# A change to a kernel

A Trainium2 kernel in raw Bass. Each change is traced through the code before it is run; then its result is given, and at the end why.

## The inputs

From the reference program:

~~~python
D_MODEL = 1024
BATCH = 1
SEQ = 1024
DEPTH = 2
CHUNK = 64
HEAD_DIM = 64
N_HEADS_A = 8
N_HEADS_B = 8
D_A = N_HEADS_A * HEAD_DIM
D_B = N_HEADS_B * HEAD_DIM
D_MIX = D_A + D_B
IN_COLS = 2 * D_A + 3 * D_B
GMLP_BLOCK = 128
ATT_LEFT_CHUNKS = 8
ATT_BAND = (ATT_LEFT_CHUNKS + 1) * CHUNK
REL_CLIP = 128
N_REL = 2 * REL_CLIP + 1
CONV_WIDTH = 31
D_CONV = D_MODEL
D_FF = ((-(-8 * D_MODEL // 3)) + 255) // 256 * 256
N_EVEN = (DEPTH + 1) // 2
N_ODD = DEPTH // 2
EPS = 1e-6
NEG_INF = -1e30
kernel_name = "hybrid_gmlp_relattn_conformerconv_encoder"
_drawn_inputs = setup_inputs
def setup_inputs(seed: int = 0) -> dict:
    key = jax.random.key(seed)
    ks = jax.random.split(key, 24)
    f32 = jnp.float32
    nrm = lambda k, shape, scale: jax.random.normal(k, shape, f32) * scale
    return {
        "x": nrm(ks[0], (BATCH, SEQ, D_MODEL), 1.0),
        "w_in": nrm(ks[1], (N_EVEN, D_MODEL, IN_COLS), D_MODEL ** -0.5),
        "w_out": nrm(ks[2], (N_EVEN, D_MIX, D_MODEL), D_MIX ** -0.5),
        "a_ln_g": 1.0 + nrm(ks[3], (N_EVEN, D_A), 0.05),
        "a_ln_b": nrm(ks[4], (N_EVEN, D_A), 0.02),
        "a_ws": nrm(ks[5], (N_EVEN, N_HEADS_A, GMLP_BLOCK, GMLP_BLOCK), GMLP_BLOCK ** -0.5),
        "a_bs": 1.0 + nrm(ks[6], (N_EVEN, N_HEADS_A, GMLP_BLOCK), 0.1),
        "b_rel": nrm(ks[7], (N_EVEN, N_HEADS_B, N_REL), 0.2),
        "c_w1": nrm(ks[8], (N_ODD, D_MODEL, 2 * D_CONV), D_MODEL ** -0.5),
        "c_b1": nrm(ks[9], (N_ODD, 2 * D_CONV), 0.02),
        "c_dw": nrm(ks[10], (N_ODD, CONV_WIDTH, D_CONV), CONV_WIDTH ** -0.5),
        "c_bdw": nrm(ks[11], (N_ODD, D_CONV), 0.02),
        "c_ln_g": 1.0 + nrm(ks[12], (N_ODD, D_CONV), 0.05),
        "c_ln_b": nrm(ks[13], (N_ODD, D_CONV), 0.02),
        "c_w2": nrm(ks[14], (N_ODD, D_CONV, D_MODEL), D_CONV ** -0.5),
        "c_b2": nrm(ks[15], (N_ODD, D_MODEL), 0.02),
        "g_mix": 1.0 + nrm(ks[16], (DEPTH, D_MODEL), 0.05),
        "g_ffn": 1.0 + nrm(ks[17], (DEPTH, D_MODEL), 0.05),
        "f_wg": nrm(ks[18], (DEPTH, D_MODEL, D_FF), D_MODEL ** -0.5),
        "f_wu": nrm(ks[19], (DEPTH, D_MODEL, D_FF), D_MODEL ** -0.5),
        "f_wd": nrm(ks[20], (DEPTH, D_FF, D_MODEL), D_FF ** -0.5),
        "g_final": 1.0 + nrm(ks[21], (D_MODEL,), 0.05),
    }
def setup_inputs(seed=0):
    import zlib
    import numpy as np
    out = dict(_drawn_inputs(seed))
    spreads = {}
    factors = {'a_ln_g': 2.973,
     'a_ln_b': 7.28,
     'b_rel': 4.524,
     'c_b1': 5.29,
     'c_bdw': 3.173,
     'c_ln_b': 6.085,
     'c_b2': 3.855,
     'c_ln_g': 2.754}
    for name, (base, spread) in spreads.items():
        noise = np.random.default_rng([zlib.crc32(name.encode()), seed]).standard_normal(out[name].shape)
        drawn = base * np.exp(spread * noise) if base else spread * noise
        out[name] = __import__('jax').numpy.asarray(drawn.astype(out[name].dtype))
    for name, factor in factors.items():
        out[name] = (out[name] * factor).astype(out[name].dtype)
    return out
~~~

## The kernel

This version passes the check below. Parts that the changes do not touch are left out, as marked.

~~~python
from contextlib import ExitStack
import concourse.bass as bass
from concourse import mybir
F32 = mybir.dt.float32
F32R = mybir.dt.float32r
ALU = mybir.AluOpType
ACT = mybir.ActivationFunctionType
AX = mybir.AxisListType
P = 128
T = 1024
D = 1024
NT = D // P
HALF = 512
HEADS = 8
HD = 64
D_FF = 2816
FT = D_FF // P
GROUPS = (8, 8, 6)
CONV_W = 31
PAD = CONV_W - 1
POOL_TAPS = (0, 8) + (10,) * (NT - 2)
EPS = 1e-6
NEG = -1e30
QUAD = 4
PAIR = 2
BAND = 640
SKEW = 256
EXT = 384
PROBS = 4
UNITS = 16
AHEAD = 4
FILL = (4, 4, 4, 4, 4, 4, 3, 3, 2) + (0,) * 7
HALF_ENDS = (1, 3, 5, 8)
DMA_RING = 1024
SBUF_FREE = DMA_RING + 128
IN_CHUNKS = 20
PRE_CHUNKS = 14
COLS = {}
# ... lines 39 to 43 left out
N_COLS = _at
def build(nc, x, w_in, w_out, w_ws, b_bs, ln_g, ln_b, rel_ext, rel_far, per_channel, w_c1, w_c2, w_gu, w_dn, out):
    ctx = ExitStack()
    with ctx:
        K = 1024
        X0, PH, PL, RAW, WH, WL, RS, CON, ARENA = (SBUF_FREE + n for n in (
            0, 32 * K, 64 * K, 96 * K, 112 * K, 120 * K, 128 * K, 132 * K, 132 * K + 3328))
        QH, QL, TMP = ARENA, ARENA + 32 * K, ARENA + 64 * K
        def at(name, shape, offset, dt=F32):
            return nc.alloc_sbuf_tensor_at(name, shape, dt, offset=offset)
        xt = at("xt", [P, NT, T], X0)
# ... lines 55 to 61 left out
        rstd = at("rstd", [P, T], RS)
        chan = at("chan", [P, N_COLS], CON)
        ones = at("ones", [P, P], CON + 1536)
        ident = at("ident", [P, P], CON + 2048)
        small = at("small", [P, 64], CON + 2560)
        eps = small[:, 0:1]
# ... lines 68 to 86 left out
        probs = at("probs", [P, PROBS, BAND], TMP + 10 * K)
        sumsq = at("sumsq", [P, T], TMP + 10 * K)
        square = at("square", [P, T], TMP + 14 * K)
        gate = at("gate", [P, T], TMP)
        up = at("up", [P, T], TMP + 4 * K)
        act = at("act", [P, T], TMP + 18 * K)
        z_pad = [at(f"z_pad{n}", [P, T + PAD], PH + 4352 * n) for n in range(2)]
        pool_sum = [at(f"pool_sum{n}", [P, T], PH + (9 + 4 * n) * K) for n in range(2)]
        scaled = [at(f"scaled{n}", [P, T], PH + (17 + 4 * n) * K) for n in range(3)]
        y = at("y", [P, NT, T], PL)
        centred_sq = at("centred_sq", [P, NT, T], PH)
        mean_b = rstd
        o_fin = at("o_fin", [P, NT, T], PH)
        ps = nc.alloc_psum_tensor("ps", [P, 8, HALF], F32)
        def pair(j):
            return ps[:, 2 * j:2 * j + 2, :].rearrange("p a n -> p (a n)")
        rel_rows = nc.dram_tensor("rel_rows", (P, HEADS * EXT), F32, kind="Internal").ap()
        def sem(name):
            return nc.alloc_semaphore(name)
        x_loaded = [sem(f"x_loaded{n}") for n in range(NT)]
        chan_loaded, tables_loaded, rel_spread, skew_loaded = sem("chan_loaded"), sem("tables_loaded"), sem("rel_spread"), sem("skew_loaded")
# ... lines 108 to 112 left out
        squared, sum_added = sem("squared"), sem("sum_added")
# ... lines 114 to 119 left out
        qk_fixed, v_fixed, skew_fixed, yb_taken = sem("qk_fixed"), sem("v_fixed"), sem("skew_fixed"), sem("yb_taken")
        half_done, half_taken = sem("half_done"), sem("half_taken")
        scores_done, near_biased, near_ready = sem("scores_done"), sem("near_biased"), sem("near_ready")
        shift_ready, exp_done, prob_step, probs_ready = sem("shift_ready"), sem("exp_done"), sem("prob_step"), sem("probs_ready")
        probs_turned, probs_t_ready, pv_done = sem("probs_turned"), sem("probs_t_ready"), sem("pv_done")
        yb_hi_ready, skew_masked, mask_set = sem("yb_hi_ready"), sem("skew_masked"), sem("mask_set")
        silu_done, product_ready, act_hi_ready, act_ready = sem("silu_done"), sem("product_ready"), sem("act_hi_ready"), sem("act_ready")
        sigmoid_done, tap_done, z_cleared = sem("sigmoid_done"), sem("tap_done"), sem("z_cleared")
        cln_sums, cln_centred, cln_added, cln_added_pool = sem("cln_sums"), sem("cln_centred"), sem("cln_added"), sem("cln_added_pool")
        cln_root, cln_scaled, cln_silu, cln_step = sem("cln_root"), sem("cln_scaled"), sem("cln_silu"), sem("cln_step")
        z_ready, tap_scaled, tap_folded = sem("z_ready"), sem("tap_scaled"), sem("tap_folded")
        s_hi_ready, s_ready = sem("s_hi_ready"), sem("s_ready")
        out_ready, out_stored = sem("out_ready"), sem("out_stored")
        def scaled_before(n):
            return 0 if type(n) is int and n < 2 else n * POOL_TAPS[2] + (POOL_TAPS[1] - 2 * POOL_TAPS[2])
        def folded_before(n):
            return 0 if type(n) is int and n < 2 else n * (POOL_TAPS[2] - 1) + (POOL_TAPS[1] - 1 - 2 * (POOL_TAPS[2] - 1))
        def taps_before(n):
            if type(n) is int and n < 2:
                return n * (CONV_W + 1)
            each = CONV_W - POOL_TAPS[2] + 1
            return n * each + (2 * (CONV_W + 1) - POOL_TAPS[1] - 2 * each)
        def conv_pairs(body, pe_like):
            body(0)
            with pe_like.Fori(1, NT // 2 - 1) as i:
                body(i)
            body(NT // 2 - 1)
        def keys(t):
            tiles = min(t + 1, 5)
            near = min(tiles, 2) * P
            return tiles, near, tiles * P - near
        START = 1
# ... lines 152 to 170 left out
        def _(sp):
            def load_pairs(c0, first, pairs, src):
                with sp.Fori(first, pairs) as r:
                    i = sp.snap(r)
                    for j in range(PAIR):
                        sp.wait_ge(w_lo_ready, i * PAIR + (c0 + j - 1))
                        s = src(i, j)
                        sp.dma_start(raw[:, j, 0:s.shape[-1]], s).then_inc(raw_loaded[j], 16)
            sp.dma_start(raw[:, 0, :], w_in[0]).then_inc(raw_loaded[0], 16)
            sp.dma_start(chan[:, :], per_channel).then_inc(chan_loaded, 16)
            for n in range(NT):
                sp.dma_start(xt[:, n, :], x[n]).then_inc(x_loaded[n], 16)
                if n == 3:
                    sp.dma_start(raw[:, 1, :], w_in[1]).then_inc(raw_loaded[1], 16)
            load_pairs(0, 1, 2, lambda i, j: w_in[i * PAIR + j])
            sp.dma_start(ws[:, :, :], w_ws.rearrange("j h i -> j h i")).then_inc(tables_loaded, 16)
            sp.dma_start(lng[:, :], bass.AP(tensor=ln_g.tensor, offset=0, ap=[[0, P], [1, 512]])).then_inc(tables_loaded, 16)
            sp.dma_start(lnb[:, :], bass.AP(tensor=ln_b.tensor, offset=0, ap=[[0, P], [1, 512]])).then_inc(tables_loaded, 16)
            for hh in range(2):
                sp.dma_start(bsb[64 * hh:64 * hh + 64, :, :],
                             bass.AP(tensor=b_bs.tensor, offset=hh * P, ap=[[0, HD], [2 * P, 4], [1, P]])).then_inc(tables_loaded, 16)
            sp.dma_start(far, bass.AP(tensor=rel_far.tensor, offset=0, ap=[[0, P], [1, HEADS]])).then_inc(tables_loaded, 16)
            sp.dma_start(rel_rows, bass.AP(tensor=rel_ext.tensor, offset=0, ap=[[0, P], [1, HEADS * EXT]])).then_inc(rel_spread, 16)
            load_pairs(0, 2, PRE_CHUNKS // PAIR, lambda i, j: w_in[i * PAIR + j])
            sp.wait_ge(rel_spread, 16)
            sp.wait_ge(gates_done, 4)
            sp.wait_ge(va_step, 24)
            sp.dma_start(skew[:, :, :], bass.AP(tensor=rel_rows.tensor, offset=P - 1, ap=[[HEADS * EXT - 1, P], [EXT, HEADS], [1, SKEW]])
                         ).then_inc(skew_loaded, 16)
            load_pairs(0, PRE_CHUNKS // PAIR, IN_CHUNKS // PAIR, lambda i, j: w_in[i * PAIR + j])
            load_pairs(c_out, 0, NT // PAIR, lambda i, j: w_out[i * PAIR + j])
            for layer in range(2):
                if layer == 1:
                    load_pairs(c_conv, 0, 2 * NT // PAIR, lambda i, j: w_c1[i * PAIR + j])
                    load_pairs(c_proj, 0, NT // PAIR, lambda i, j: w_c2[i * PAIR + j])
                for c_up, c_dn, g, f0 in ffn_at[layer]:
                    load_pairs(c_up, 0, 2 * g // PAIR, lambda i, j: w_gu[layer, i * PAIR + (2 * f0 + j)])
                    load_pairs(c_dn, 0, NT // PAIR, lambda i, j: w_dn[layer, i * PAIR + j, :, f0 * P:(f0 + g) * P])
            for n in range(NT):
                sp.wait_ge(out_ready, n + 1)
                sp.dma_start(out[n], o_fin[:, n, :]).then_inc(out_stored, 16)
            sp.wait_ge(out_stored, 16 * NT)
        @block.gpsimd
        def _(pool):
            pool.memset(ones[:, :], 1.0).then_inc(consts_set, 1)
            pool.memset(eps, EPS).then_inc(eps_set, 1)
            pool.memset(ident[:, :], 0.0).then_inc(ident_set, 1)
            pool.wait_ge(ident_set, 1)
            pool.affine_select(out=ident[:, :], in_=ident[:, :], compare_op=ALU.not_equal, fill=1.0, base=0,
                               pattern=[[-1, P]], channel_multiplier=1).then_inc(ident_set, 1)
            pool.memset(mask_row[:, 0:64], 0.0).then_inc(mask_set, 1)
            pool.memset(mask_row[:, 64:P], NEG).then_inc(mask_set, 1)
            def low(c, s):
                pool.wait_ge(w_hi_ready, c + 1)
                pool.tensor_tensor(w_lo[:, s, :], raw[:, s, :], w_hi[:, s, :].bitcast(F32), ALU.subtract).then_inc(w_lo_ready, 1)
            def split_low(first, last):
                with pool.Fori(first, last) as i:
                    for j in range(PAIR):
                        low(i * PAIR + j, j)
            split_low(0, (IN_CHUNKS + 2) // PAIR)
            for n in range(NT - 1):
                pool.wait_ge(mix_hi_ready, n + 1)
                y = au[:, 4 + n, :] if n < 4 else yb[:, n - 4, :]
                pool.tensor_tensor(p_lo[:, n, :], y, p_hi[:, n, :].bitcast(F32), ALU.subtract).then_inc(mix_ready, 1)
            split_low((IN_CHUNKS + 2) // PAIR, (c_conv + 6) // PAIR)
            def conv_sums(i):
                for e in range(2):
                    n = i * 2 + e
                    peeled = type(n) is int
                    taps = POOL_TAPS[n + 1 if peeled and n + 1 < NT else 2]
                    acc = pool_sum[(e + 1) % 2]
                    splits = not peeled or n + 2 < NT - 0 and n < NT - 2
                    for k in range(1, taps if not (peeled and n + 1 >= NT) else 0):
                        if splits and k in (taps // 3, 2 * taps // 3):
                            low(n * 2 + (c_conv + 6 + (0 if k == taps // 3 else 1)), 0 if k == taps // 3 else 1)
                        if k == 1:
                            pool.wait_ge(tap_scaled, scaled_before(n + 1) + 2)
                            pool.tensor_tensor(acc[:, :], scaled[0][:, :], scaled[1][:, :], ALU.add).then_inc(tap_folded, 1)
                        else:
                            pool.wait_ge(tap_folded, folded_before(n + 1) + (k - 1))
                            pool.wait_ge(tap_scaled, scaled_before(n + 1) + (k + 1))
                            pool.tensor_tensor(acc[:, :], acc[:, :], scaled[k % 3][:, :], ALU.add).then_inc(tap_folded, 1)
            conv_pairs(conv_sums, pool)
            for n in range(1, NT // 2):
                pool.wait_ge(cln_step, n + 1)
                if n > 1:
                    pool.wait_ge(cln_added_pool, n - 1)
                pool.tensor_tensor(centred_sq[:, 0, :], centred_sq[:, 0, :], centred_sq[:, n, :], ALU.add).then_inc(cln_added_pool, 1)
            split_low((c_conv + 18) // PAIR, chunks // PAIR)
        @block.tensor
        def _(pe):
            def product(j, k, m_hi, m_lo, tiles, bank, halves=(0, 1)):
                hi, lo = (w[:, j % 2, k * P:(k + 1) * P] for w in (w_hi, w_lo))
                for n, (w, m) in enumerate(((hi, m_hi), (hi, m_lo), (lo, m_hi))):
                    for half in halves:
                        last = pe.matmul(ps[:, bank(half), :], w, m[:, k, half * HALF:(half + 1) * HALF],
                                         start=(k == 0 and n == 0), stop=(k == tiles - 1 and n == 2))
                return last
            def chunk(c, j, m_hi, m_lo, tiles, ready=None, free=None):
                pe.wait_ge(w_lo_ready, c + 1)
                if type(c) is not int or c >= QUAD:
# ... lines 272 to 278 left out
                last.then_inc(gemm_done, 1)
            def quad(c, m_hi, m_lo, tiles, ready=None, free=None, stats=None):
                after = 1 if stats == 0 else 0
                for j in range(QUAD):
                    if j == 3 and stats is not None:
                        pe.wait_ge(root_ready, stats + 1)
                    chunk(c + j, j, m_hi, m_lo, tiles, ready if j == 0 else None, free(j) if free else None)
                    if j == after and stats is not None:
                        norm_stats(stats)
            def quads(c0, n, m_hi, m_lo, tiles, ready, stats=None):
                first = 0
                if stats is not None:
                    quad(c0, m_hi, m_lo, tiles, ready, stats=stats)
                    first = 1
                with pe.Fori(first, n) as i:
                    quad(i * QUAD + c0, m_hi, m_lo, tiles, ready)
            def norm_stats(k):
                pe.wait_ge(sum_added, 9 * (k + 1))
                for half in range(2):
                    last = pe.matmul(ps[:, 6 + half, :], ones[:, :], sumsq[:, half * HALF:(half + 1) * HALF], start=True, stop=True)
                last.then_inc(stats_done, 1)
            def h_of(k):
                return lambda t: (h_ready, NT * k + t + 1)
            pe.sem_inc(pv_done, START)
            pe.sem_inc(probs_turned, PROBS)
            pe.wait_ge(consts_set, 1)
            quads(0, 2, p_hi, p_lo, NT, h_of(0), stats=0)
            pe.wait_ge(ident_set, 2)
            pe.wait_ge(gelu_done, 4)
            pe.wait_ge(evacuated, 8)
            for b in range(8):
                for m in range(4):
                    last = pe.transpose(ps[:, b, m * P:(m + 1) * P], au[:, m, b * P:(b + 1) * P], ident[:, :])
# ... lines 312 to 355 left out
            def turn(m, u):
                pe.wait_ge(probs_ready, m * UNITS + (u + 1))
                pe.wait_ge(probs_t_ready, START + m * UNITS + u)
                for k in range(keys(u // 2)[0]):
                    last = pe.transpose(ps[:, 4 + k // 4, (k % 4) * P:(k % 4 + 1) * P], probs[:, u % PROBS, k * P:(k + 1) * P], ident[:, :])
                last.then_inc(probs_turned, 1)
# ... lines 362 to 410 left out
            for layer in range(2):
                if layer == 1:
                    def conv_chunk(c, j, ready=None):
                        pe.wait_ge(w_lo_ready, c + 1)
                        pe.wait_ge(evacuated, c - 1)
                        for k in range(NT):
                            if ready is not None:
                                pe.wait_ge(*ready(k))
                            last = product(j, k, q_hi, q_lo, NT, lambda half: 2 * j + half)
                        last.then_inc(gemm_done, 1)
                    def conv_total(n, first=False, last=False):
                        pe.wait_ge(tap_done, START + taps_before(n + 1))
                        for half in range(2):
                            step = pe.matmul(ps[:, half, :], ones[:, :], y[:, n, half * HALF:(half + 1) * HALF], start=first, stop=last)
                        if last:
                            step.then_inc(cln_sums, 1)
                    conv_chunk(c_conv, 0, h_of(2))
                    norm_stats(2)
# ... lines 429 to 431 left out
                    def conv_step(i):
                        for e in range(2):
                            n = i * 2 + e
                            peeled = type(n) is int
                            if not peeled or n + 2 < NT:
                                conv_chunk(n * 2 + (c_conv + 4), 0)
                            if not peeled or n + 2 < NT:
                                conv_chunk(n * 2 + (c_conv + 5), 1)
                    conv_pairs(conv_step, pe)
                    pe.wait_ge(evacuated, c_proj)
                    for n in range(NT):
                        conv_total(n, first=n == 0, last=n == NT - 1)
                    pe.wait_ge(cln_added_pool, NT // 2 - 1)
                    for n in (0, 4):
                        if n:
                            pe.wait_ge(cln_added, 3)
                        for half in range(2):
                            last = pe.matmul(ps[:, 2 + half, :], ones[:, :], centred_sq[:, n, half * HALF:(half + 1) * HALF],
                                             start=(n == 0), stop=(n == 4))
                    last.then_inc(cln_sums, 1)
                    pe.wait_ge(cln_root, 1)
                    quads(c_proj, 2, p_hi, p_lo, NT, lambda k: (s_ready, k + 1))
                done = FT * layer
                for n, (c_up, c_dn, g, f0) in enumerate(ffn_at[layer]):
                    norm = 1 + 2 * layer
                    quads(c_up, 2 * g // QUAD, q_hi, q_lo, NT, h_of(norm), stats=norm if n == 0 else None)
                    base = done + f0
                    quads(c_dn, 2, p_hi, p_lo, g, lambda k: (act_ready, START + base + k + 1))
            norm_stats(4)
        @block.scalar
        def _(se):
            def apart():
                se.wait_ge(eps_set, 1)
            def split_ahead(c, j, read=None):
                s = j % PAIR
                if type(c) is int and c + 2 >= chunks:
                    return
                q = c + (2 - s)
                se.wait_ge(raw_loaded[s], q * 8 + 16)
                if type(c) is not int or c >= 0:
                    se.wait_ge(*(read or (gemm_done, c + 1)))
                se.activation(w_hi[:, s, :], raw[:, s, :], ACT.Copy).then_inc(w_hi_ready, 1)
            def quads(c0, n, work=None, tail=False):
                def body(i, c):
                    for j in range(QUAD):
                        split_ahead(c + j, j)
                        if work is not None:
                            work(i, j, c + j)
                with se.Fori(0, n - 1 if tail else n) as i:
                    body(i, i * QUAD + c0)
                if tail:
                    body(n - 1, (n - 1) * QUAD + c0)
            def prepare(k, n, gain, hi, split=True, square_too=True):
                if not square_too:
                    se.activation(hi[:, n, :], xt[:, n, :], ACT.Copy, scale=gain).then_inc(h_hi_ready, 1)
                    return
                se.wait_ge(sum_added, n + (9 * k + 1))
                if type(n) is not int:
                    apart()
                if split:
                    se.activation(hi[:, n, :], xt[:, n, :], ACT.Copy, scale=gain).then_inc(h_hi_ready, 1)
                se.activation(square[:, :], xt[:, n, :], ACT.Square).then_inc(squared, 1)
            def root(k):
                se.wait_ge(stats_done, k + 1)
                se.activation(rstd[:, :], pair(3), ACT.Sqrt, bias=eps, scale=1.0 / D).then_inc(root_ready, 1)
            def gain(name, n):
                return chan[:, bass.ds(n + COLS[name], 1)]
            se.sem_inc(exp_done, START)
            se.sem_inc(probs_t_ready, START)
            split_ahead(-2, 0)
            se.wait_ge(chan_loaded, 16)
            for n in range(NT):
                se.wait_ge(x_loaded[n], 16)
                prepare(0, n, gain("g_mix", n), p_hi, square_too=False)
                if n == 3:
                    split_ahead(-1, 1)
            for n in range(NT):
                se.wait_ge(sum_added, n)
                se.activation((square, rstd)[n % 2][:, :], xt[:, n, :], ACT.Square).then_inc(squared, 1)
                if n == 4:
                    split_ahead(0, 0)
            se.wait_ge(sum_added, 9)
            se.wait_ge(eps_set, 1)
            root(0)
            split_ahead(1, 1)
            def gelu(i, j, c):
                se.wait_ge(evacuated, c + 1)
                tile = au[:, i * QUAD + j, :]
                apart()
                se.activation(tile, tile, ACT.Gelu_apprx_tanh).then_inc(gelu_done, 1)
            for j in range(QUAD):
                if j >= 2:
# ... lines 524 to 528 left out
            for b in range(8):
                se.wait_ge(va_turned, b + 1)
                se.activation(va_tok[:, b, :], ps[:, b, :], ACT.Copy).then_inc(va_copied, 1)
            se.wait_ge(ln_stats, 16)
            se.activation(small[:, 32:40], small[:, 16:32].rearrange("p (b s) -> p b s", s=2)[:, :, 1], ACT.Sqrt, bias=eps
# ... lines 534 to 537 left out
            for n, b in enumerate((4, 5, 6, 7, 0, 1, 2, 3)):
                se.wait_ge(vb_turned, n + 1)
                se.activation(vb_tok[:, b, :], ps[:, b, :], ACT.Copy).then_inc(vb_copied, 1)
            def exps(m, u):
                tiles, near, farther = keys(u // 2)
                s = 40 + 8 * (u % 2)
                se.wait_ge(probs_turned, m * UNITS + (u + 1))
                se.wait_ge(shift_ready, m * UNITS + (u + 1))
                se.activation(probs[:, u % PROBS, 0:tiles * P], pair(u % 2)[:, HALF - farther:HALF + near], ACT.Exp,
                              bias=small[:, s + 2:s + 3], accum_out=small[:, s + 3:s + 4]).then_inc(exp_done, 1)
            def copy_turned(m, u):
                n = keys(u // 2)[0] * P
                se.wait_ge(probs_turned, m * UNITS + (u + 1 + PROBS))
                se.wait_ge(pv_done, START + m * UNITS + u)
                se.activation(probs_t[:, 0:n], pair(2)[:, 0:n], ACT.Copy).then_inc(probs_t_ready, 1)
            def y_high(t):
                se.wait_ge(pv_done, START + 3 * UNITS + (2 * t + 2))
                se.activation(p_hi[:, 7, t * P:(t + 1) * P], ps[:, 6, 0:P], ACT.Copy).then_inc(yb_hi_ready, 1)
            def heads(m, final):
                for s in range(UNITS):
# ... lines 558 to 582 left out
            def down(k, name, hi):
                def work(i, j, c):
                    se.wait_ge(evacuated, c + 1)
                    n = i * QUAD + j
                    prepare(k, n, gain(name, n + (8 if name == "g_mix" or k == 3 else 0)), hi, split=k < 4)
                return work
            quads(c_out, 2, down(1, "g_ffn", q_hi))
            for layer in range(2):
                if layer == 1:
                    root(2)
                    def sigmoid(n):
                        se.wait_ge(evacuated, n * 2 + (c_conv + 2))
                        se.wait_ge(z_ready, START + n)
                        if type(n) is not int:
                            apart()
                        se.activation(act[:, :], up[:, :], ACT.Sigmoid, bias=gain("c_b1", n + 8)).then_inc(sigmoid_done, 1)
                    def scale_taps(n, first, last, taps):
                        for k in range(first, last):
# ... lines 601 to 613 left out
                            if k == 0:
                                se.activation(slot[:, :], z, ACT.Identity, scale=weight, bias=gain("c_bdw", n)).then_inc(tap_scaled, 1)
                            else:
                                se.activation(slot[:, :], z, ACT.Copy, scale=weight).then_inc(tap_scaled, 1)
                    split_ahead(c_conv, 0)
                    split_ahead(c_conv + 1, 1)
# ... lines 620 to 634 left out
                                scale_taps(n + 1, cuts[part], cuts[part + 1], taps)
                                if more and part < 2:
                                    split_ahead(n * 2 + (c_conv + 4 + part), part)
                            if more:
                                sigmoid(n + 2)
                    conv_pairs(conv_step, se)
                    for n in range(NT):
                        se.wait_ge(cln_centred, n + 1)
                        se.activation(centred_sq[:, n, :], y[:, n, :], ACT.Square).then_inc(cln_step, 1)
                    se.wait_ge(cln_sums, 2)
                    se.activation(mean_b[:, :], pair(1), ACT.Sqrt, bias=eps, scale=1.0 / D).then_inc(cln_root, 1)
                    for n in range(NT):
                        se.wait_ge(cln_scaled, n + 2)
                        buf = (gate, up)[n % 2]
                        se.activation(buf[:, :], buf[:, :], ACT.Silu, scale=gain("c_ln_g", n), bias=gain("c_ln_b", n)).then_inc(cln_silu, 1)
                        se.wait_ge(cln_silu, n + 1)
                        se.activation(p_hi[:, n, :], buf[:, :], ACT.Copy).then_inc(s_hi_ready, 1)
                    quads(c_proj, 2, down(3, "g_ffn", q_hi))
                norm = 1 + 2 * layer
                root(norm)
                for n, (c_up, c_dn, g, f0) in enumerate(ffn_at[layer]):
                    base = FT * layer + f0
                    def inner(i, j, c):
                        f = i * 2 + (base + j // 2)
                        if j % 2 == 0:
                            se.wait_ge(evacuated, c + 1)
                            se.wait_ge(product_ready, START + f)
                            se.activation(act[:, :], gate[:, :], ACT.Silu).then_inc(silu_done, 1)
                        else:
                            se.wait_ge(product_ready, START + f + 1)
                            apart()
                            se.activation(p_hi[:, i * 2 + j // 2, :], up[:, :], ACT.Copy).then_inc(act_hi_ready, 1)
                    quads(c_up, 2 * g // QUAD, inner)
                    last = n == len(GROUPS) - 1
                    work = down(2 + 2 * layer, "g_mix", q_hi) if last else None
                    quads(c_dn, 2, work, tail=last and layer == 1)
            root(4)
        @block.vector
        def _(ve):
            def evacuate(c, j, dst, factor=None):
                ve.wait_ge(gemm_done, c + 1)
                if factor is None:
                    ve.tensor_tensor(dst, pair(j), rstd[:, :], ALU.mult).then_inc(evacuated, 1)
                else:
                    ve.scalar_tensor_tensor(out=dst, in0=pair(j), scalar=factor, in1=rstd[:, :], op0=ALU.mult, op1=ALU.mult
                                            ).then_inc(evacuated, 1)
            def quads(c0, n, work):
                with ve.Fori(0, n) as i:
                    for j in range(QUAD):
                        work(i, j, i * QUAD + (c0 + j))
            def clear_sum(k):
                if k:
                    ve.wait_ge(stats_done, k)
                ve.memset(sumsq[:, :], 0.0).then_inc(sum_added, 1)
            def low_part(k, n, gain, hi, lo):
                ve.wait_ge(h_hi_ready, n + (NT * k + 1))
                ve.scalar_tensor_tensor(out=lo[:, n, :], in0=xt[:, n, :], scalar=gain, in1=hi[:, n, :].bitcast(F32),
                                        op0=ALU.mult, op1=ALU.subtract).then_inc(h_ready, 1)
            def add_square(k, n):
                ve.wait_ge(squared, n + (NT * k + 1))
                ve.wait_ge(sum_added, n + (9 * k + 1))
                added = rstd if k == 0 and n % 2 else square
                ve.tensor_tensor(sumsq[:, :], sumsq[:, :], added[:, :], ALU.add).then_inc(sum_added, 1)
            def invert(k):
                ve.wait_ge(root_ready, k + 1)
                ve.reciprocal(rstd[:, :], rstd[:, :]).then_inc(rstd_ready, 1)
                ve.wait_ge(rstd_ready, k + 1)
            def gain(name, n):
                return chan[:, bass.ds(n + COLS[name], 1)]
            for counted in (product_ready, act_ready, tap_done, z_ready):
                ve.sem_inc(counted, START)
            ve.sem_inc(yb_taken, START)
            ve.sem_inc(half_taken, START)
            ve.sem_inc(qk_fixed, 4)
            clear_sum(0)
            ve.wait_ge(chan_loaded, 16)
            for n in range(NT):
# ... lines 712 to 723 left out
            for b in range(8):
                ve.bn_aggr(small[:, 16 + 2 * b:18 + 2 * b], square[:, 6 * b:6 * b + 6]).then_inc(ln_stats, 1)
            ve.wait_ge(ln_root, 1)
            ve.reciprocal(small[:, 32:40], small[:, 32:40]).then_inc(ln_var_ready, 1)
            ve.wait_ge(ln_var_ready, 1)
            ve.wait_ge(ln_stats, 16)
            for b in range(8):
                ve.tensor_scalar(va_tok[:, b, :], va_tok[:, b, :], small[:, 16 + 2 * b:17 + 2 * b], small[:, 32 + b:33 + b],
                                 ALU.subtract, ALU.mult).then_inc(va_step, 1)
            ve.wait_ge(va_step, 8)
            for b in range(8):
                ve.tensor_tensor(va_tok[:, b, :], va_tok[:, b, :], lng[:, :], ALU.mult).then_inc(va_step, 1)
            ve.wait_ge(va_step, 16)
            for b in range(8):
# ... lines 738 to 740 left out
            for m in range(4):
# ... lines 742 to 747 left out
                ve.wait_ge(gelu_done, 8)
                ve.tensor_tensor(au[:, 4 + m, :], buf[:, :], au[:, 4 + m, :], ALU.mult).then_inc(ya_ready, 1)
            evacuate(12, 0, q_fix[:, :], float(HD) ** -0.5)
            ve.wait_ge(skew_loaded, 16)
# ... lines 752 to 775 left out
            def shift(m, u):
                s = 40 + 8 * (u % 2)
                ve.wait_ge(near_ready, m * UNITS + (u + 1))
                if u >= 4:
                    ve.tensor_scalar(small[:, s + 2:s + 3], small[:, s:s + 1], small[:, s + 1:s + 2], -1.0, ALU.max, ALU.mult
                                     ).then_inc(shift_ready, 1)
                else:
                    ve.tensor_scalar(small[:, s + 2:s + 3], small[:, s + 1:s + 2], -1.0, None, ALU.mult).then_inc(shift_ready, 1)
            def invert_sum(m, u):
                s = 40 + 8 * (u % 2)
                ve.wait_ge(exp_done, START + m * UNITS + (u + 1))
                ve.reciprocal(small[:, s + 4:s + 5], small[:, s + 3:s + 4]).then_inc(prob_step, 1)
            def normalise(m, u):
                s = 40 + 8 * (u % 2)
                n = keys(u // 2)[0] * P
                ve.wait_ge(prob_step, m * UNITS + (u + 1))
                ve.tensor_scalar(probs[:, u % PROBS, 0:n], probs[:, u % PROBS, 0:n], small[:, s + 4:s + 5], None, ALU.mult
                                 ).then_inc(probs_ready, 1)
# ... lines 794 to 804 left out
            def copy_v(m, first, last):
                ve.tensor_copy(v_fix[:, first:last, :], vb_tok[:, first:last, bass.ds(m * P, P)] if type(m) is not int else
                               vb_tok[:, first:last, m * P:(m + 1) * P]).then_inc(v_fixed, 1)
# ... lines 808 to 862 left out
            def down(k, name, bias=None):
                def work(i, j, c):
                    n = i * QUAD + j
                    ve.wait_ge(gemm_done, c + 1)
                    if bias is None:
                        ve.tensor_tensor(xt[:, n, :], pair(j), xt[:, n, :], ALU.add).then_inc(evacuated, 1)
                    else:
                        ve.scalar_tensor_tensor(out=xt[:, n, :], in0=pair(j), scalar=gain(bias, n), in1=xt[:, n, :],
                                                op0=ALU.add, op1=ALU.add).then_inc(evacuated, 1)
                    if k is not None:
                        ve.wait_ge(evacuated, c + 1)
                        if k < 4:
                            low_part(k, n, gain(name, n + (8 if name == "g_mix" or k == 3 else 0)), q_hi, q_lo)
                        add_square(k, n)
                return work
# ... lines 878 to 880 left out
            for layer in range(2):
                if layer == 1:
# ... lines 883 to 886 left out
                    def make_z(n, parity):
                        ve.wait_ge(sigmoid_done, n + 1)
                        ve.scalar_tensor_tensor(out=z_pad[parity][:, PAD:PAD + T], in0=gate[:, :], scalar=gain("c_b1", n), in1=act[:, :],
                                                op0=ALU.add, op1=ALU.mult).then_inc(z_ready, 1)
                    def take(n, j, again=True):
                        if j == 0 and (type(n) is not int or n > 0):
                            ve.wait_ge(z_ready, START + n)
                        evacuate(n * 2 + (c_conv + j), j, (gate, up)[j][:, :])
# ... lines 895 to 897 left out
                    def conv_step(i):
                        for e in range(2):
# ... lines 900 to 911 left out
                            for k in range(taps):
# ... lines 913 to 917 left out
                                if k == 0 and first:
                                    ve.tensor_scalar(total, taken, weight, gain("c_bdw", n), ALU.mult, ALU.add).then_inc(tap_done, 1)
                                elif k == 0:
                                    ve.wait_ge(tap_folded, folded_before(n + 1))
                                    ve.scalar_tensor_tensor(out=total, in0=taken, scalar=weight, in1=pool_sum[e][:, :], op0=ALU.mult,
                                                            op1=ALU.add).then_inc(tap_done, 1)
                                elif k == 1:
                                    ve.tensor_scalar(total, taken, weight, None, ALU.mult).then_inc(tap_done, 1)
                                else:
                                    leaves = k % 2 and k + 2 >= taps
# ... lines 928 to 936 left out
                    conv_pairs(conv_step, ve)
                    ve.wait_ge(cln_sums, 1)
                    for n in range(NT):
                        ve.scalar_tensor_tensor(out=y[:, n, :], in0=pair(0), scalar=-1.0 / D, in1=y[:, n, :], op0=ALU.mult, op1=ALU.add
                                                ).then_inc(cln_centred, 1)
                    for n, (into, tile) in enumerate(((4, 5), (6, 7), (4, 6))):
                        ve.wait_ge(cln_step, max(tile, into) + 1)
                        if n == 2:
                            ve.wait_ge(cln_added, 2)
                        ve.tensor_tensor(centred_sq[:, into, :], centred_sq[:, into, :], centred_sq[:, tile, :], ALU.add
                                         ).then_inc(cln_added, 1)
                    ve.wait_ge(cln_root, 1)
                    ve.reciprocal(mean_b[:, :], mean_b[:, :]).then_inc(cln_scaled, 1)
                    ve.wait_ge(cln_scaled, 1)
                    def conv_low(n):
                        ve.wait_ge(s_hi_ready, n + 1)
                        buf = (gate, up)[n % 2]
                        ve.tensor_tensor(p_lo[:, n, :], buf[:, :], p_hi[:, n, :].bitcast(F32), ALU.subtract).then_inc(s_ready, 1)
                    for n in range(NT):
                        if n >= 2:
                            conv_low(n - 2)
                            ve.wait_ge(s_ready, n - 1)
                        buf = (gate, up)[n % 2]
                        ve.tensor_tensor(buf[:, :], y[:, n, :], mean_b[:, :], ALU.mult).then_inc(cln_scaled, 1)
                    conv_low(NT - 2)
                    conv_low(NT - 1)
                    ve.wait_ge(cln_sums, 2)
                    clear_sum(3)
                    quads(c_proj, 2, down(3, "g_ffn", bias="c_b2"))
                norm = 1 + 2 * layer
                invert(norm)
                clear_sum(2 + 2 * layer)
                for n, (c_up, c_dn, g, f0) in enumerate(ffn_at[layer]):
                    base = FT * layer + f0
                    def inner(i, j, c):
                        f = i * 2 + (base + j // 2)
# ... lines 973 to 977 left out
                        ve.wait_ge(silu_done, f + 1)
                        ve.wait_ge(evacuated, c + 1)
                        ve.tensor_tensor(up[:, :], up[:, :], act[:, :], ALU.mult).then_inc(product_ready, 1)
                        ve.wait_ge(act_hi_ready, f + 1)
                        k = i * 2 + j // 2
                        ve.tensor_tensor(p_lo[:, k, :], up[:, :], p_hi[:, k, :].bitcast(F32), ALU.subtract).then_inc(act_ready, 1)
                    quads(c_up, 2 * g // QUAD, inner)
                    last = n == len(GROUPS) - 1
                    quads(c_dn, 2, down(2 + 2 * layer if last else None, "g_mix"))
            invert(4)
            for n in range(NT):
                ve.scalar_tensor_tensor(out=o_fin[:, n, :], in0=xt[:, n, :], scalar=gain("g_final", n), in1=rstd[:, :],
                                        op0=ALU.mult, op1=ALU.mult).then_inc(out_ready, 1)
def kernel(x, w_in, w_out, a_ln_g, a_ln_b, a_ws, a_bs, b_rel, c_w1, c_b1, c_dw, c_bdw, c_ln_g, c_ln_b, c_w2, c_b2,
           g_mix, g_ffn, f_wg, f_wu, f_wd, g_final):
    import numpy as np
    import concourse.bacc as bacc
    from concourse import mybir as mb
    from concourse.bass_utils import run_bass_kernel_spmd
    def by_chunk(w):
        w = np.asarray(w)
        k, n = w.shape
        return w.reshape(k // P, P, n // P, P).transpose(2, 1, 0, 3).reshape(n // P, P, k)
    def by_partition(v):
        v = np.asarray(v)
        return v.reshape(-1, P).T
    wi = by_chunk(w_in[0])
    order = [4, 5, 6, 7, 0, 1, 2, 3, 16, 17, 18, 19, 8, 12, 9, 13, 10, 14, 11, 15]
    c1 = by_chunk(c_w1[0])
    rel = np.asarray(b_rel)[0][:, ::-1]
    ext = np.concatenate([np.broadcast_to(rel[:, :1], (HEADS, P - 1)), rel[:, :EXT - P + 1]], axis=1)
    dw = np.asarray(c_dw)[0].T.reshape(NT, P, CONV_W).transpose(1, 0, 2).reshape(P, NT * CONV_W)
    arrays = {
        "x": np.asarray(x)[0].T.reshape(NT, P, T),
        "w_in": wi[order],
        "w_out": by_chunk(w_out[0]),
        "w_ws": np.asarray(a_ws)[0].transpose(2, 0, 1),
        "b_bs": np.asarray(a_bs)[0],
        "ln_g": np.asarray(a_ln_g),
        "ln_b": np.asarray(a_ln_b),
        "rel_ext": ext,
        "rel_far": rel[:, :1].reshape(1, HEADS),
        "per_channel": np.concatenate([by_partition(v) for v in (g_mix, g_ffn, g_final, c_b1, c_bdw, c_ln_g, c_ln_b, c_b2)] + [dw], axis=1),
        "w_c1": np.stack([c1[:NT], c1[NT:]], axis=1).reshape(2 * NT, P, D),
        "w_c2": by_chunk(c_w2[0]),
        "w_gu": np.stack([np.stack([by_chunk(f_wg[n]), by_chunk(f_wu[n])], axis=1).reshape(2 * FT, P, D) for n in range(2)]),
        "w_dn": np.stack([by_chunk(f_wd[n]) for n in range(2)]),
    }
    arrays = {k: np.ascontiguousarray(v) for k, v in arrays.items()}
    nc = bacc.Bacc("TRN2", target_bir_lowering=False, num_devices=1, dynamic_dma_scratch_size=DMA_RING)
    args = {k: nc.dram_tensor(f"in_{k}", v.shape, mb.dt.from_np(v.dtype), kind="ExternalInput").ap() for k, v in arrays.items()}
    args["out"] = nc.dram_tensor("out", (NT, P, T), mb.dt.float32, kind="ExternalOutput").ap()
    build(nc, **args)
    r = run_bass_kernel_spmd(nc, [{f"in_{k}": v for k, v in arrays.items()}], core_ids=[0])
    return np.ascontiguousarray(r.results[0]["out"].reshape(D, T).T).reshape(1, T, D)
~~~

## The check

Each version is built for the chip and then run in the instruction-level simulator with its race detector on. The run must end, and the outputs must be finite and agree with the reference within bounds. A version can fail by a data race, a semaphore race, a deadlock, NaN or inf, wrong values, a read of memory that it has not written, or a refusal by the build. The simulator fills memory that was never written with NaN and refuses most reads of bytes that still belong to an earlier tile. The race detector takes semaphore waits and drains, with what follows from them, as order. Queue order serves between TensorE's matmuls and transposes, except in the row-tile case below; on another engine it does not order a compute instruction's write after an earlier compute instruction's read, whatever the distance. It also counts as data races, when nothing orders them, two engines on one PSUM bank and 32-partition quadrant, reads included; two matmuls from different row tiles of one tiling mode into one bank and quadrant; and two Pool instructions in which different Q7 cores both read or both write the same 16 partitions, the cores being counted from each operand's start partition. A wait on an engine's compute instruction covers its earlier compute instructions. Most reads of SBUF or PSUM bytes last written under another tensor's name are refused, padding included.

## Change 1, to the kernel above

~~~diff
--- before.py
+++ after.py
@@ -93,9 +93,9 @@
         z_pad = [at(f"z_pad{n}", [P, T + PAD], PH + 4352 * n) for n in range(2)]
         pool_sum = [at(f"pool_sum{n}", [P, T], PH + (9 + 4 * n) * K) for n in range(2)]
         scaled = [at(f"scaled{n}", [P, T], PH + (17 + 4 * n) * K) for n in range(3)]
+        diagonals = at("diagonals", [P, 8, P], TMP + 14 * K)
         y = at("y", [P, NT, T], PL)
         centred_sq = at("centred_sq", [P, NT, T], PH)
-        mean_b = rstd
         o_fin = at("o_fin", [P, NT, T], PH)
         ps = nc.alloc_psum_tensor("ps", [P, 8, HALF], F32)
         def pair(j):
@@ -126,8 +126,9 @@
         silu_done, product_ready, act_hi_ready, act_ready = sem("silu_done"), sem("product_ready"), sem("act_hi_ready"), sem("act_ready")
         sigmoid_done, tap_done, z_cleared = sem("sigmoid_done"), sem("tap_done"), sem("z_cleared")
         cln_sums, cln_centred, cln_added, cln_added_pool = sem("cln_sums"), sem("cln_centred"), sem("cln_added"), sem("cln_added_pool")
-        cln_root, cln_scaled, cln_silu, cln_step = sem("cln_root"), sem("cln_scaled"), sem("cln_silu"), sem("cln_step")
+        cln_scaled, cln_silu, cln_step = sem("cln_scaled"), sem("cln_silu"), sem("cln_step")
         z_ready, tap_scaled, tap_folded = sem("z_ready"), sem("tap_scaled"), sem("tap_folded")
+        column_sums, column_root, column_step, rows_ready = sem("column_sums"), sem("column_root"), sem("column_step"), sem("rows_ready")
         s_hi_ready, s_ready = sem("s_hi_ready"), sem("s_ready")
         out_ready, out_stored = sem("out_ready"), sem("out_stored")
         def scaled_before(n):
@@ -299,6 +300,17 @@
                 last.then_inc(stats_done, 1)
             def h_of(k):
                 return lambda t: (h_ready, NT * k + t + 1)
+            def sum_columns(tiles):
+                for b in range(8):
+                    for n, tile in enumerate(tiles):
+                        last = pe.matmul(ps[:, 6, b:b + 1], tile[:, b * P:(b + 1) * P], ones[:, 0:1],
+                                         start=(n == 0), stop=(n == len(tiles) - 1))
+                last.then_inc(column_sums, 1)
+            def spread(r):
+                for b in range(8):
+                    pe.wait_ge(column_step, r * 9 + b + 2)
+                    last = pe.matmul(ps[:, 4 + b // 4, (b % 4) * P:(b % 4 + 1) * P], ones[:, :], diagonals[:, b, :], start=True, stop=True)
+                last.then_inc(rows_ready, 1)
             pe.sem_inc(pv_done, START)
             pe.sem_inc(probs_turned, PROBS)
             pe.wait_ge(consts_set, 1)
@@ -442,14 +454,9 @@
                     for n in range(NT):
                         conv_total(n, first=n == 0, last=n == NT - 1)
                     pe.wait_ge(cln_added_pool, NT // 2 - 1)
-                    for n in (0, 4):
-                        if n:
-                            pe.wait_ge(cln_added, 3)
-                        for half in range(2):
-                            last = pe.matmul(ps[:, 2 + half, :], ones[:, :], centred_sq[:, n, half * HALF:(half + 1) * HALF],
-                                             start=(n == 0), stop=(n == 4))
-                    last.then_inc(cln_sums, 1)
-                    pe.wait_ge(cln_root, 1)
+                    pe.wait_ge(cln_added, 3)
+                    sum_columns([centred_sq[:, 0, :], centred_sq[:, 4, :]])
+                    spread(0)
                     quads(c_proj, 2, p_hi, p_lo, NT, lambda k: (s_ready, k + 1))
                 done = FT * layer
                 for n, (c_up, c_dn, g, f0) in enumerate(ffn_at[layer]):
@@ -457,7 +464,9 @@
                     quads(c_up, 2 * g // QUAD, q_hi, q_lo, NT, h_of(norm), stats=norm if n == 0 else None)
                     base = done + f0
                     quads(c_dn, 2, p_hi, p_lo, g, lambda k: (act_ready, START + base + k + 1))
-            norm_stats(4)
+            pe.wait_ge(sum_added, 9 * 5)
+            sum_columns([sumsq[:, :]])
+            spread(1)
         @block.scalar
         def _(se):
             def apart():
@@ -491,6 +500,9 @@
                 if split:
                     se.activation(hi[:, n, :], xt[:, n, :], ACT.Copy, scale=gain).then_inc(h_hi_ready, 1)
                 se.activation(square[:, :], xt[:, n, :], ACT.Square).then_inc(squared, 1)
+            def root_of_columns(r):
+                se.wait_ge(column_sums, r + 1)
+                se.activation(small[:, 32:40], ps[:, 6, 0:8], ACT.Sqrt, bias=eps, scale=1.0 / D).then_inc(column_root, 1)
             def root(k):
                 se.wait_ge(stats_done, k + 1)
                 se.activation(rstd[:, :], pair(3), ACT.Sqrt, bias=eps, scale=1.0 / D).then_inc(root_ready, 1)
@@ -506,7 +518,8 @@
                 if n == 3:
                     split_ahead(-1, 1)
             for n in range(NT):
-                se.wait_ge(sum_added, n)
+                if n:
+                    se.wait_ge(sum_added, n)
                 se.activation((square, rstd)[n % 2][:, :], xt[:, n, :], ACT.Square).then_inc(squared, 1)
                 if n == 4:
                     split_ahead(0, 0)
@@ -641,10 +654,9 @@
                     for n in range(NT):
                         se.wait_ge(cln_centred, n + 1)
                         se.activation(centred_sq[:, n, :], y[:, n, :], ACT.Square).then_inc(cln_step, 1)
-                    se.wait_ge(cln_sums, 2)
-                    se.activation(mean_b[:, :], pair(1), ACT.Sqrt, bias=eps, scale=1.0 / D).then_inc(cln_root, 1)
+                    root_of_columns(0)
                     for n in range(NT):
-                        se.wait_ge(cln_scaled, n + 2)
+                        se.wait_ge(cln_scaled, n + 1)
                         buf = (gate, up)[n % 2]
                         se.activation(buf[:, :], buf[:, :], ACT.Silu, scale=gain("c_ln_g", n), bias=gain("c_ln_b", n)).then_inc(cln_silu, 1)
                         se.wait_ge(cln_silu, n + 1)
@@ -668,7 +680,7 @@
                     last = n == len(GROUPS) - 1
                     work = down(2 + 2 * layer, "g_mix", q_hi) if last else None
                     quads(c_dn, 2, work, tail=last and layer == 1)
-            root(4)
+            root_of_columns(1)
         @block.vector
         def _(ve):
             def evacuate(c, j, dst, factor=None):
@@ -699,6 +711,13 @@
                 ve.wait_ge(root_ready, k + 1)
                 ve.reciprocal(rstd[:, :], rstd[:, :]).then_inc(rstd_ready, 1)
                 ve.wait_ge(rstd_ready, k + 1)
+            def invert_columns(r):
+                ve.wait_ge(column_root, r + 1)
+                ve.reciprocal(small[:, 32:40], small[:, 32:40]).then_inc(column_step, 1)
+                ve.wait_ge(column_step, r * 9 + 1)
+                for b in range(8):
+                    ve.tensor_scalar(diagonals[:, b, :], ident[:, :], small[:, 32 + b:33 + b], None, ALU.mult).then_inc(column_step, 1)
+                ve.wait_ge(rows_ready, r + 1)
             def gain(name, n):
                 return chan[:, bass.ds(n + COLS[name], 1)]
             for counted in (product_ready, act_ready, tap_done, z_ready):
@@ -945,9 +964,7 @@
                             ve.wait_ge(cln_added, 2)
                         ve.tensor_tensor(centred_sq[:, into, :], centred_sq[:, into, :], centred_sq[:, tile, :], ALU.add
                                          ).then_inc(cln_added, 1)
-                    ve.wait_ge(cln_root, 1)
-                    ve.reciprocal(mean_b[:, :], mean_b[:, :]).then_inc(cln_scaled, 1)
-                    ve.wait_ge(cln_scaled, 1)
+                    invert_columns(0)
                     def conv_low(n):
                         ve.wait_ge(s_hi_ready, n + 1)
                         buf = (gate, up)[n % 2]
@@ -957,10 +974,9 @@
                             conv_low(n - 2)
                             ve.wait_ge(s_ready, n - 1)
                         buf = (gate, up)[n % 2]
-                        ve.tensor_tensor(buf[:, :], y[:, n, :], mean_b[:, :], ALU.mult).then_inc(cln_scaled, 1)
+                        ve.tensor_tensor(buf[:, :], y[:, n, :], pair(2), ALU.mult).then_inc(cln_scaled, 1)
                     conv_low(NT - 2)
                     conv_low(NT - 1)
-                    ve.wait_ge(cln_sums, 2)
                     clear_sum(3)
                     quads(c_proj, 2, down(3, "g_ffn", bias="c_b2"))
                 norm = 1 + 2 * layer
@@ -984,9 +1000,9 @@
                     quads(c_up, 2 * g // QUAD, inner)
                     last = n == len(GROUPS) - 1
                     quads(c_dn, 2, down(2 + 2 * layer if last else None, "g_mix"))
-            invert(4)
+            invert_columns(1)
             for n in range(NT):
-                ve.scalar_tensor_tensor(out=o_fin[:, n, :], in0=xt[:, n, :], scalar=gain("g_final", n), in1=rstd[:, :],
+                ve.scalar_tensor_tensor(out=o_fin[:, n, :], in0=pair(2), scalar=gain("g_final", n), in1=xt[:, n, :],
                                         op0=ALU.mult, op1=ALU.mult).then_inc(out_ready, 1)
 def kernel(x, w_in, w_out, a_ln_g, a_ln_b, a_ws, a_bs, b_rel, c_w1, c_b1, c_dw, c_bdw, c_ln_g, c_ln_b, c_w2, c_b2,
            g_mix, g_ffn, f_wg, f_wu, f_wd, g_final):
~~~

### Trace

1. Hunks in order.
 - `diagonals` is added, [P, 8, P] fp32, at TMP+14K. `mean_b` goes.
 - `cln_root` goes; `column_sums`, `column_root`, `column_step` and `rows_ready` come.
 - PE gets `sum_columns` (bank 6, columns 0..7) and `spread` (banks 4 and 5).
 - PE conv norm: the `ones` reduction into banks 2 and 3 becomes `wait_ge(cln_added, 3)`, `sum_columns`, `spread(0)`.
 - PE tail: `norm_stats(4)` becomes a wait for 45, `sum_columns([sumsq])`, `spread(1)`.
 - ACT gets `root_of_columns`, writing small[32:40]; its first square loop skips the wait at n=0; the `cln_scaled` threshold becomes n+1; `root(4)` is replaced.
 - DVE gets `invert_columns`. The conv scale reads pair(2), `wait_ge(cln_sums, 2)` goes, and the final scale reads pair(2) with xt.

2. Is the column arithmetic right? A matmul gives lhsT.T @ rhs. With lhsT = tile[:, b*128:(b+1)*128] and rhs = ones[:, 0:1], the output [128,1] holds for token b*128+m the sum over the 128 channel partitions. Tiles 0 and 4 of `centred_sq` hold the totals: Pool folds 1, 2, 3 into 0; DVE folds 5 into 4, 7 into 6, 6 into 4. Both are summed. ACT takes sqrt(sum/D + eps) over eight columns. DVE inverts, then `ident * small[:, 32+b]` puts r[b,p] on diagonal p. ones.T @ diagonal gives r[b,n] in every partition, at bank 4+b//4, columns (b%4)*128. b=0 gives bank 4 column 0; b=3 column 384; b=7 bank 5 column 384. `pair(2)` flattens this as token b*128+n. The layout holds.

3. Do the start flags damage sums in bank 6? The Trainium skill (PSUM page) says a first matmul clears written bits of the whole bank on the quadrants it writes, not data, and that two groups open at once in one bank and quadrant cannot both start with a first matmul. For b=0 the order is tile 0 start, tile 4 accumulate; b=1 opens only afterwards. Column 0 is finished by then and only loses its bit. With one tile (r=1), every matmul is start and stop. `spread` never accumulates. No open group is cleared.

4. Counts of `column_step`. Round 0: the reciprocal makes 1, and DVE waits r*9+1 = 1; the scales make 2..9; PE waits b+2, so 2 for b=0 and 9 for b=7. Round 1: reciprocal 10, wait 10, scales 11..18; PE waits 11..18. The other three semaphores rise once per round, with waits at r+1. Only one engine increments each. All match.

5. Could the new waits form a cycle? `cln_sums` reaches 1 after `conv_total`; DVE centres, ACT squares, Pool reaches `cln_added_pool` 3, DVE reaches `cln_added` 3. These all precede `invert_columns(0)` in DVE's program. PE then sums, ACT roots, DVE scales, PE spreads, DVE passes `rows_ready`. No later event is needed. No remaining printed wait asks for `cln_sums` 2, `cln_root` or `stats_done` 5. `cln_scaled` lost the reciprocal's increment, and ACT's n+1 matches: n=0 waits 1, n=7 waits 8.

6. Bytes of `diagonals`: 8*128*4 = 4096, TMP+14K to TMP+18K. These are exactly the bytes of `square`, and `act` starts at 18K. Before round 0, DVE's reads of `square` for norm 2 precede `sum_added` 27, which PE awaits in `norm_stats(2)`, and PE's later `column_sums` carries that to ACT and DVE. Could a conv partial sum of the left-out lines live there? Those lines are not printed; any such read by DVE comes before the final `tap_done` that PE's `conv_total` awaits, so it would be covered as well.

7. After round 0, ACT writes `square` in `down(3)`. `prepare` waits `sum_added` n+28; count 28 comes from `clear_sum(3)`, which DVE issues after waiting `rows_ready` 1, hence after PE's diagonal reads. Before round 1, `sum_added` 45 includes the last read of `square`, and PE waits 9*5 = 45. DVE gets `column_root` from that chain. Each read follows a write under its own name: `diagonals` is rewritten in full each round.

8. Is `ident` still present and ordered for DVE? It is at CON+2048, 512 bytes, ending where `small` begins. Pool's second `ident_set` is awaited by PE, and PE's `column_sums` then reaches DVE through ACT. Small[32:40] was last read by the `va_tok` scales, which were waited on by later `va_step` counts; attention's printed scratch starts at 40, and eps is column 0. The root's writes and the round-1 rewrite are chained by `column_sums` after `column_step`.

9. Banks 4 and 5 in round 0: PE waits `evacuated` c_proj, so earlier FFN drains are finished. DVE reads pair(2) eight times, for n=0..7. May PE overwrite it with chunk c_proj+2? Chunk 0 needs `(s_ready, k + 1)` up to 8; the wait is partly inside left-out lines of `chunk`, but `ready` is passed for j == 0. `s_ready` 8 comes from `conv_low(7)`, after the last pair(2) read. Chunk 2 follows on PE. Closed.

10. Bank 6: ACT's read of columns 0..7 starts after all 8 or 16 matmuls. The next PE writes to bank 6 (c_proj chunk 3) follow `column_step` waits that follow `column_root`. Before round 0, `root(2)` read banks 6 and 7; DVE's conv evacuations use that root, and PE has waited for them. During `spread`, nobody reads 4 or 5. At round 1, the last residual additions have drained banks 4 to 7 before `sum_added` 45.

11. Removed `wait_ge(cln_sums, 2)` guarded what? `p_hi` (PH) overlays `centred_sq`, and `p_lo` overlays `y`. ACT writes `p_hi` only after `column_sums` 1, which follows PE's reads and, through `cln_added` 3 and `cln_added_pool` 3, DVE's and Pool's. `y` readers on other engines: PE by `cln_sums` 1, ACT squares by `cln_step` 8. `clear_sum(3)` still waits `stats_done` 3. `rstd` is next written by `root(3)` behind `stats_done` 4, after all its conv readers.

12. First square loop: at n=0 the old wait was for 0, which never held anything. n=2 still waits 2, the memset plus the first addition. No change.

13. Operand rules: each new DVE instruction has at most one PSUM input; `scalar_tensor_tensor` takes pair(2) and xt with an SBUF scalar. ACT reads PSUM, writes fp32 SBUF. Matmul outputs are fp32 of 1 or 128 columns, inside one bank; operands are fp32 SBUF. The final product commutes: r * g * x. `o_fin` at PH follows all PE reads of `p_hi` by `rows_ready` 2.

14. Four semaphores replace one, far from a visible excess. The riskiest new access is DVE's repeated reading of pair(2) while PE heads into the projection; `s_ready` at 8 closes it. The second is `diagonals` over `square`, closed by `sum_added` 28 and 45. No fault is found, so a pass is forecast, with slight doubt for the one-column fp32 matmul and the left-out lines.

Verdict before the run: it passes the check (chance of passing: 88 in 100).

### Result

The version passed the check.

## Why change 1 passed

A near version failed with a data race:

~~~text
PsumBankConflict: PSUM bank conflict (core 0): Activation READ(ps) and the earlier DVE READ(ps) both use PSUM bank 4, partitions 0-31, and nothing orders them: the earlier instruction is DVE instruction #1088 and engine Activation is only synchronized with DVE instructions through #1082.
[cut]
~~~

From that version to this one (the hunks that bear on the fault; 4 others are left out):

~~~diff
--- before.py
+++ after.py
@@ -690,9 +681,5 @@
                     work = down(2 + 2 * layer, "g_mix", q_hi) if last else None
                     quads(c_dn, 2, work, tail=last and layer == 1)
-            for n in range(2):
-                se.activation(scaled_x[:, n, :], xt[:, 6 + n, :], ACT.Copy, scale=gain("g_final", 6 + n)).then_inc(pool_inputs, 1)
             root_of_columns(1)
-            se.wait_ge(rows_ready, 2)
-            se.activation(rows[:, :], pair(2), ACT.Copy).then_inc(pool_inputs, 1)
         @block.vector
         def _(ve):
@@ -1015,5 +1002,5 @@
                     quads(c_dn, 2, down(2 + 2 * layer if last else None, "g_mix"))
             invert_columns(1)
-            for n in range(6):
+            for n in range(NT):
                 ve.scalar_tensor_tensor(out=o_fin[:, n, :], in0=pair(2), scalar=gain("g_final", n), in1=xt[:, n, :],
                                         op0=ALU.mult, op1=ALU.mult).then_inc(out_ready, 1)
~~~

The sensitive place is PSUM banks 4 and 5 after `spread(1)`. The checker's rule, confirmed by the message and by the Trainium skill's PSUM page, is that two engines may not access one bank and quadrant unordered, even when both only read.

In this version DVE is the only printed reader there: `in0=pair(2)` runs over `for n in range(NT)` after `invert_columns(1)` ends with `ve.wait_ge(rows_ready, r + 1)`. ACT's last read is `ps[:, 6, 0:8]`, in bank 6, and it comes before `column_root`. In the conv norm, ACT reads no PSUM while DVE reads `pair(2)`: it works on `gate` and `up` and copies them to `p_hi`. PE cannot return to these banks until `(s_ready, k + 1)` reaches 8.

The near version added `se.activation(rows[:, :], pair(2), ACT.Copy)` behind `se.wait_ge(rows_ready, 2)`. DVE's final products started on the same semaphore, so PE's writes were ordered before both readers, but the readers were not ordered against each other. The message names bank 4, with ACT's and DVE's reads of `ps`. Likely #1082 is the last diagonal scale and #1088 the sixth product.

On a chip. No chip run of this version is shown, and a pass in the simulator leaves that open.

The trace in hindsight. The forecast was right. Steps 9 and 10 decided it: they order PE's writes against the DVE reads of `pair(2)` and keep ACT's read in bank 6. Recounted: `column_step` waits are 2 to 9 and 11 to 18, `clear_sum(3)` gives 28, and the tail waits for 45. The trace never asked directly whether ACT reads banks 4 or 5 beside DVE after `spread`, which is the near version's fault; step 10 covers only the time during `spread`. The pass settles, for the simulator, the doubt about the one-column fp32 matmul and about the conv lines left out in step 6. Step 11's overlay of `p_hi` and `p_lo` rests on left-out declarations.

To carry over. When a result stays in PSUM and is read in place instead of being copied to SBUF, list every engine that reads that bank after the producer's semaphore. One shared wait on the producer does not order two readers on different engines.
